# A change to a kernel

A Trainium2 kernel in raw Bass. Each change is traced through the code before it is run; then its result is given, and at the end why.

## The inputs

From the reference program:

~~~python
D_MODEL = 1024
BATCH = 1
SEQ = 256
DEPTH = 2
DEC_BATCH = 8
DEC_SEQ = 8
PAST_LEN = 2048
PAGE_SIZE = 128
A_HEADS = 8
A_HEAD = 64
A_WIDTH = A_HEADS * A_HEAD
LORA_W = 64
LORA_A = 64
LORA_G = 160
SHIFT_W = 3 * A_WIDTH + LORA_W + LORA_A + LORA_G
A_SPLITS = [A_WIDTH, 2 * A_WIDTH, 3 * A_WIDTH, 3 * A_WIDTH + LORA_W, 3 * A_WIDTH + LORA_W + LORA_A]
GN_EPS_A = 64e-5
B_HEADS = 8
B_DK = 64
B_DV = 128
B_QK = B_HEADS * B_DK
B_V = B_HEADS * B_DV
RET_W = 2 * B_QK + 2 * B_V
RET_CHUNK = 128
ROPE_BASE = 10000.0
GN_EPS_B = 1e-5
IN_W = SHIFT_W + RET_W + 2 * D_MODEL
D_FF = -(-8 * D_MODEL // (3 * 256)) * 256
RMS_EPS = 1e-6
kernel_name = 'hybrid_rwkv7_retention_decoder'
_drawn_inputs = setup_inputs
def setup_inputs(seed: int = 0) -> dict:
    key = jax.random.key(seed)
    ks = jax.random.split(key, 32)
    f32 = jnp.float32
    nrm = lambda k, shape, s: jax.random.normal(k, shape, f32) * s
    gain = lambda k, shape: 1.0 + 0.05 * jax.random.normal(k, shape, f32)
    return {
        'x_prompt': nrm(ks[0], (BATCH, SEQ, D_MODEL), 1.0),
        'x_sample': nrm(ks[1], (DEC_BATCH, DEC_SEQ, D_MODEL), 1.0),
        'state_wkv': nrm(ks[2], (DEPTH, DEC_BATCH, A_HEADS, A_HEAD, A_HEAD), 0.1),
        'state_ret': nrm(ks[3], (DEPTH, DEC_BATCH, B_HEADS, B_DK, B_DV), 0.1),
        'state_shift': nrm(ks[4], (DEPTH, DEC_BATCH, SHIFT_W), 1.0),
        'norm_mix_pre': gain(ks[5], (DEPTH, D_MODEL)),
        'w_in': nrm(ks[6], (DEPTH, D_MODEL, IN_W), D_MODEL ** -0.5),
        'mu_shift': jax.random.uniform(ks[7], (DEPTH, SHIFT_W), f32),
        'w0': jax.random.uniform(ks[8], (DEPTH, A_WIDTH), f32, -6.0, 0.0),
        'lora_w_up': nrm(ks[9], (DEPTH, LORA_W, A_WIDTH), 0.5 * LORA_W ** -0.5),
        'a0': nrm(ks[10], (DEPTH, A_WIDTH), 0.3),
        'lora_a_up': nrm(ks[11], (DEPTH, LORA_A, A_WIDTH), 0.5 * LORA_A ** -0.5),
        'lora_g_up': nrm(ks[12], (DEPTH, LORA_G, A_WIDTH), LORA_G ** -0.5),
        'k_k': 0.85 + 0.02 * jax.random.normal(ks[13], (DEPTH, A_WIDTH), f32),
        'k_a': gain(ks[14], (DEPTH, A_WIDTH)),
        'r_k': nrm(ks[15], (DEPTH, A_HEADS, A_HEAD), 0.1),
        'gn_a_gain': gain(ks[16], (DEPTH, A_WIDTH)),
        'gn_a_bias': nrm(ks[17], (DEPTH, A_WIDTH), 0.02),
        'w_out_a': nrm(ks[18], (DEPTH, A_WIDTH, D_MODEL), A_WIDTH ** -0.5),
        'gn_b_gain': gain(ks[19], (DEPTH, B_V)),
        'gn_b_bias': nrm(ks[20], (DEPTH, B_V), 0.02),
        'w_out_b': nrm(ks[21], (DEPTH, B_V, D_MODEL), B_V ** -0.5),
        'w_o': nrm(ks[22], (DEPTH, D_MODEL, D_MODEL), D_MODEL ** -0.5),
        'norm_mix_post': gain(ks[23], (DEPTH, D_MODEL)),
        'norm_ffn_pre': gain(ks[24], (DEPTH, D_MODEL)),
        'w_ffn_gate': nrm(ks[25], (DEPTH, D_MODEL, D_FF), D_MODEL ** -0.5),
        'w_ffn_up': nrm(ks[26], (DEPTH, D_MODEL, D_FF), D_MODEL ** -0.5),
        'w_ffn_down': nrm(ks[27], (DEPTH, D_FF, D_MODEL), D_FF ** -0.5),
        'norm_ffn_post': gain(ks[28], (DEPTH, D_MODEL)),
    }
def setup_inputs(seed=0):
    import zlib
    import numpy as np
    out = dict(_drawn_inputs(seed))
    spreads = {}
    factors = {'gn_a_bias': 3.285, 'gn_b_bias': 2.971}
    for name, (base, spread) in spreads.items():
        noise = np.random.default_rng([zlib.crc32(name.encode()), seed]).standard_normal(out[name].shape)
        drawn = base * np.exp(spread * noise) if base else spread * noise
        out[name] = __import__('jax').numpy.asarray(drawn.astype(out[name].dtype))
    for name, factor in factors.items():
        out[name] = (out[name] * factor).astype(out[name].dtype)
    return out
~~~

## The kernel

This version passes the check below. Parts that the changes do not touch are left out, as marked.

~~~python
import numpy as np
import concourse.bass as bass
from concourse import mybir
from concourse.alu_op_type import AluOpType as ALU
from contextlib import ExitStack
DEPTH, D, KT = 2, 1024, 8
TP, NSEQ, SEQ_S = 256, 8, 8
TS = NSEQ * SEQ_S
T = TP + TS
HP, C = 4, 64
NST = HP + 1
NCHUNK = TP // C
# ... lines 13 to 18 left out
T_ZA, T_QK, T_V, T_GATE, T_GAB = 0, 15, 23, 31, 39
# ... lines 20 to 30 left out
X_GROUP_OF = [i for i, (a, b) in enumerate(X_GROUPS) for _ in range(a, b)]
# ... lines 32 to 35 left out
for _n, _w in (("mix_pre", 8), ("mix_post", 8), ("ffn_pre", 8), ("ffn_post", 8), ("mu", ZA), ("w0", 4), ("a0", 4),
               ("k_k", 4), ("k_a", 4), ("r_k", 4), ("gna_g", 4), ("gna_b", 4), ("gnb_g", 8), ("gnb_b", 8)):
# ... lines 38 to 56 left out
PIECE_AT = {at: (n // 3, THIRDS[n % 3]) for n, at in enumerate((2, 5, 8, 12, 16, 20, 24, 28, 32, 37, 42, 48))}
# ... lines 58 to 70 left out
JOB_AT = {j: i + 1 for i, j in enumerate(JOBS)}
# ... lines 72 to 75 left out
V_AT, A_AT, P_AT = ({op: i + 1 for i, op in enumerate(ops)} for ops in (V_OPS, A_OPS, P_OPS))
SEQ = [("w", 0), ("u", 0), ("ys", 0), ("w", 1), ("u", 1), ("as0", SAMPLE), ("ys", 1), ("w", 2), ("as1", SAMPLE), ("u", 2),
       ("as2", SAMPLE), ("ys", 2), ("as3", SAMPLE), ("w", 3), ("w", SAMPLE), ("u", 3), ("u", SAMPLE), ("ys", 3), ("y", SAMPLE),
       ("s0", SAMPLE), ("s1", SAMPLE), ("s2", SAMPLE), ("s3", SAMPLE)]
# ... lines 80 to 84 left out
TAIL = [("gate", 0), ("s", 0), ("mean", 0), ("mean", 1), ("s", 1), ("gate", 1), ("s", 2), ("mean", 2), ("mean", 3), ("gate", 2),
        ("var", 0), ("var", 1), ("s", 3), ("var", 2), ("var", 3)]
BONUS_AFTER = [("as0", SAMPLE), ("as1", SAMPLE), ("as2", SAMPLE), ("as3", SAMPLE)]
TAIL_USES = [n for n in TAIL if n[0] not in ("s", "gate")]
SEQ_AT = {n: i + 1 for i, n in enumerate(SEQ)}
EVAC = [q for n in SEQ if n[0] not in ("as0", "as1", "as2") for q in ([("state", n[1]), n] if n[0] == "ys" else [n])]
EVAC_AT = {n: i + 1 for i, n in enumerate(EVAC)}
# ... lines 92 to 94 left out
OPS_AT = {n: i + 1 for i, n in enumerate(OPS)}
# ... lines 96 to 99 left out
BESIDE = {("u", 0): [("y'", 0), ("s'", 0)], ("as0", SAMPLE): [("w'", SAMPLE)], ("as1", SAMPLE): [("y'", SAMPLE)]}
for _c in range(1, NCHUNK):
    BESIDE |= {("ys", _c - 1): [("w'", _c)], ("w", _c): [("s'", _c)], ("u", _c): [("y'", _c)]}
# ... lines 103 to 109 stand in the diff
    ACT = mybir.ActivationFunctionType
    AX = mybir.AxisListType
    ctx = ExitStack()
    with ctx:
        def sb(name, cols, dt=F32):
            return ctx.enter_context(nc.sbuf_tensor(name, [128, cols], dt))
# ... lines 116 to 118 left out
        def at(name, kb, cols, dt=F32):
            assert kb * KB + cols * 4 <= 126 * KB
            return nc.alloc_sbuf_tensor_at(name, [128, cols], dt, offset=int(arena_base + kb * KB))
# ... lines 122 to 125 left out
        h_hi, h_lo = sb("h_hi", 8 * T + 64, F32R), sb("h_lo", 8 * T + 64, F32R)
# ... lines 127 to 136 left out
        sig, cs, p_in, p_prev, p_inv, a_gate, kk, tmp4 = (at(n, 5 * i, 4 * T) for i, n in enumerate(
            ("sig", "cs", "p_in", "p_prev", "p_inv", "a_gate", "kk", "tmp4")))
        xt, makt, e_sq, m_sq = (at(n, 5 * i, 1280) for i, n in enumerate(("xt", "makt", "e_sq", "m_sq")))
# ... lines 140 to 148 left out
        g_a, bonus = at("g_a", 99, 1280), at("bonus", 104, 1280)
# ... lines 150 to 158 left out
        w_v, s_v, w_vs = (at(n, kb, 256) for n, kb in (("w_v", 94), ("s_v", 95), ("w_vs", 96)))
        v_exp, u_exp = [at("v_exp0", 20, 256), at("v_exp1", 21, 256)], [at("u_exp0", 22, 256), at("u_exp1", 23, 256)]
        y_a, sq_a = at("y_a", 70, 1280), at("sq_a", 75, 1280)
# ... lines 162 to 170 left out
        v_sum, cross_sum = [at("v_sum0", 49.5, 5), at("v_sum1", 49.625, 5)], at("cross_sum", 49.75, 1)
        kdk, kexp = at("kdk", 90, 256), at("kexp", 91, 256)
# ... lines 173 to 179 stand in the diff
        tmp1 = at("tmp1", 106, T)
# ... lines 181 to 186 stand in the diff
        opened = dense + core[3:5]
        banks = core + [dense[2], dense[0], dense[1]]
# ... lines 189 to 200 left out
        def many(n, *names, unit=1):
            return [Signal(name, n, unit) for name in names]
# ... lines 203 to 212 left out
        dve_step, = many(DVE_STEPS, "dve_step")
        pool_step, = many(POOL_STEPS, "pool_step")
# ... lines 215 to 234 left out
        bonus_in, bonus_out, ya_ready = many(HP, "bonus_in", "bonus_out", "ya_ready")
        ret_upd_evac, = many(2 * HP, "ret_upd_evac")
        lora_done, lora_evac = many(12, "lora_done", "lora_evac")
# ... lines 238 to 244 stand in the diff
        round_v, = many(len(V_OPS), "round_v")
        round_a, = many(len(A_OPS), "round_a")
# ... lines 247 to 252 left out
        act_step, = many(ACT_STEPS, "act_step")
        seq_ops, = many(len(OPS), "seq_ops")
        rotated, = many(8, "rotated")
# ... lines 256 to 259 left out
        var_b, yb_high, yb_ready, m_ready = many(8, "var_b", "yb_high", "yb_ready", "m_ready")
        v_summed, v_centred, squared_b, root_b, yb_done = many(HP, "v_summed", "v_centred", "squared_b", "root_b", "yb_done")
# ... lines 262 to 291 left out
        def ch(t, c, lo=0, hi=T):
            return t[:, c * T + lo:c * T + hi]
# ... lines 294 to 318 left out
        ident, blk, pick, ones = (fx[:, o:o + 128] for o in (F_ID, F_BLK, F_PICK, F_ONES))
        i2 = fx[:, F_I2:F_I2 + C]
        def vec_of(layer):
            def vec(name, c, n=1):
                o = layer * NPV + PV[name][0] + c
                return pv[:, o:o + n]
# ... lines 325 to 343 left out
        def _(sp):
# ... lines 345 to 348 left out
            for i in range(4):
                cols = slice(2 * i * T, (2 * i + 2) * T)
                sp.dma_start(x[:, cols], x_t[:, cols]).then_inc(x_loaded[i], 16)
# ... lines 352 to 364 left out
            for i, (lo, hi) in enumerate(X_GROUPS):
# ... lines 366 to 369 left out
        def _(pool):
            def plus_one(t, s):
                return pool.tensor_tensor(pairs(t, s, C), pairs(t, s, C), bc(i2, 1, 4), ALU.add)
            def by_seq(t):
                return t.rearrange("p m (s t) -> p m s t", s=NSEQ)
            pool.memset(h_hi[:, 8 * T:].bitcast(F32), 0.0).then_inc(pad_ready, 1)
            pool.memset(h_lo[:, 8 * T:].bitcast(F32), 0.0).then_inc(pad_ready, 1)
            pool.wait_ge(fixed_loaded, 16)
            for layer in range(DEPTH):
# ... lines 379 to 403 left out
                steps = [0]
                def link(ins):
                    steps[0] += 1
                    ins.then_inc(pool_step.sem, 1)
                def rotate(i):
                    if i in (0, HP):
                        both = cos_sin[:, :].rearrange("p (a t) -> p a t", a=2)
                        link(pool.tensor_tensor(both, both, bc(root[:, :], 1, 2), ALU.mult))
                        pool.wait_ge(*pool_step(layer, steps[0]))
                    link(pool.tensor_tensor(ch(qk_rot, i), ch(qk_rot, i), cos_sin[:, T:2 * T], ALU.mult))
                    link(pool.tensor_tensor(rot_tmp[:, :], ch(qk_raw, i), cos_sin[:, 0:T], ALU.mult))
                    pool.wait_ge(*pool_step(layer, steps[0]))
                    pool.tensor_tensor(ch(qk_rot, i), ch(qk_rot, i), rot_tmp[:, :], ALU.add).then_inc(rotated.sem, 1)
                    pool.wait_ge(*rotated(layer, i + 1))
# ... lines 418 to 423 left out
                for h in range(HP):
                    s3 = s0_st[:, h * 512:(h + 1) * 512].rearrange("p (s c) -> p s c", s=NSEQ)
# ... lines 426 to 437 stand in the diff
                        pool.wait_ge(*seq_done(layer, SEQ_AT["s3", SAMPLE]))
                    elif hp >= 2:
                        pool.wait_ge(*mixed(layer, hp - 1))
                    sums = v_sum[hp % 2]
                    pool.tensor_tensor(v_cent[hp % 2][:, 0:512].rearrange("p (b h d) -> p b h d", b=2, h=2), v_pair(hp),
# ... lines 443 to 454 stand in the diff
            act.dma_start(pv[:, :].rearrange("p (d n) -> p d n", d=DEPTH), pvec.rearrange("d p n -> p d n")).then_inc(vec_loaded, 16)
            act.dma_start(fx[:, :], fixed).then_inc(fixed_loaded, 16)
# ... lines 457 to 467 left out
            def high_all(upto):
                while made[0] <= min(upto, DEPTH * NT - 1):
# ... lines 470 to 473 left out
                    act.activation(w_hi[n % RING][:, :], w_raw[n % RING][:, :], ACT.Copy).then_inc(hi_ready.sem, 1)
                    made[0] += 1
            def open_x(layer, k, gain, ready):
                for c in range(KT):
                    ready(c)
                    act.activation(ch(h_hi, c), ch(x, c), ACT.Copy, scale=vec_of(layer)(gain, c)).then_inc(h_high.sem, 1)
                    act.activation(ch(sq8, c), ch(x, c), ACT.Square).then_inc(x_squared.sem, 1)
# ... lines 481 to 490 left out
            for layer in range(DEPTH):
                vec = vec_of(layer)
                def high(upto, base=layer * NT):
                    high_all(base + upto)
                steps = [0]
                def inverse_root(dst, src, scale, bias=0.0):
                    steps[0] += 1
                    tables(LN_EXP)
                    act.activation(dst, src, ACT.Ln, bias=bias, scale=scale).then_inc(act_step.sem, 1)
                    act.wait_ge(*act_step(layer, steps[0]))
                    return act.activation(dst, dst, ACT.Exp, scale=-0.5)
                def eps(i):
                    return fx[:, F_EPS + i:F_EPS + i + 1]
                def norm_root(k):
                    act.wait_ge(*sum_done(layer, k))
                    inverse_root(root[:, :], core[0][:, 0:T], 1.0 / D, eps(0)).then_inc(rooted.sem, 1)
                def x_root(k):
                    act.wait_ge(*x_partial(layer, k))
                    act.activation(acc[:, :], core[0][:, 0:T], ACT.Copy).then_inc(x_parted.sem, 1)
# ... lines 510 to 512 left out
                    inverse_root(root[:, :], core[0][:, 0:T], 1.0 / D, eps(0)).then_inc(x_rooted.sem, 1)
# ... lines 514 to 523 left out
                def lora_out(n):
# ... lines 525 to 527 left out
                    if i < 4:
                        ins = act.activation(ch(sig, i), ps, ACT.Sigmoid, bias=vec("w0", i))
# ... lines 530 to 534 left out
                def keys(_):
                    act.wait_ge(*zs_ready(layer, 7))
                    for i in range(HP):
                        act.activation(ch(kk, i), ch(zs, 3 + i), ACT.Copy, scale=vec("k_k", i)).then_inc(kk_made.sem, 1)
                    act.wait_ge(*kk_made(layer, HP))
                    act.activation(tmp4[:, :], kk[:, :], ACT.Square).then_inc(kk_sq.sem, 1)
# ... lines 541 to 543 left out
                def qk(j):
                    act.wait_ge(*finished(layer, j))
                    high(j + RING)
                    act.activation(ch(qk_raw, j - T_QK), bank(j)[:, 0:T], ACT.Copy).then_inc(dense_evac_a.sem, 1)
# ... lines 548 to 555 left out
                act.activation(p_inv[:, :], cs[:, :], ACT.Exp, scale=DECAY).then_inc(exp_ready.sem, 1)
# ... lines 557 to 562 left out
                def values(j):
# ... lines 564 to 567 left out
                    act.activation(v_f[(j - T_V) % len(v_f)][:, :], bank(j)[:, 0:T], ACT.Copy).then_inc(v_feat.sem, 1)
                for i, slot in enumerate(ROUNDS, 1):
                    for job in map(named, slot.split()):
# ... lines 571 to 574 left out
                        if name == "kt":
                            p128 = round_bank(job)[:, :].rearrange("p (m c) -> p m c", m=4)
                            act.activation(pairs(makt, s, C), ar_of(p128, 0), ACT.Copy)
                            act.activation(pairs(mrk, s, C), ar_of(p128, 1), ACT.Copy).then_inc(round_a.sem, 1)
# ... lines 579 to 581 left out
                        act.activation(to, round_bank(job)[:, 0:256].rearrange("p (m c) -> p m c", m=4), ACT.Copy).then_inc(round_a.sem, 1)
                    if i in PIECE_AT and PIECE_AT[i][1][1] == KT:
                        values(T_V + PIECE_AT[i][0])
                def turned_values(h):
                    act.wait_ge(*v_turned(layer, h + 1))
                    vt = v_tok[:, 0:2048].rearrange("p (b c) -> p b c", b=2)
                    act.activation(vt[:, :, h * 128:(h + 1) * 128], core[4][:, 0:256].rearrange("p (b c) -> p b c", b=2), ACT.Copy)
                    own = slice(C * (h % 2), C * (h % 2) + C)
                    act.activation(v_sample(h // 2)[own], core[4][own, 256:384], ACT.Copy).then_inc(v_tok_ready.sem, 1)
                def aside(name, c):
# ... lines 592 to 594 left out
                    if name == "y'":
                        to = c4(y_a)[:, :, TP:T] if c == SAMPLE else c4(y_a)[:, :, c * C:(c + 1) * C]
# ... lines 597 to 602 left out
                    act.activation(to, ps, ACT.Copy).then_inc(aside_evac.sem, 1)
# ... lines 604 to 621 left out
                act.wait_ge(*rotated(layer, 8))
# ... lines 623 to 630 left out
                for what, i in TAIL:
                    if what == "gate" and i == 0:
                        gates(T_GATE, T_GATE + 1)
                    elif what == "gate":
                        act.wait_ge(*finished(layer, T_GATE + i))
                        high(T_GATE + i + RING)
                    elif what == "mean":
                        act.wait_ge(*cent_a(layer, i + 1))
                        act.activation(ch(sq_a, i), ch(y_a, i), ACT.Square).then_inc(squared_a.sem, 1)
                        tables(LN_EXP)
                    elif what == "var":
                        tables(LN_EXP)
                        act.wait_ge(*var_a(layer, i + 1))
                        act.activation(ch(sq_a, i), core[TAIL_USES.index((what, i)) % 2][:, 0:T], ACT.Ln, bias=eps(1), scale=1.0 / C)\
# ... lines 645 to 647 left out
                act.activation(sq_a[:, :], sq_a[:, :], ACT.Exp, scale=-0.5).then_inc(root_a.sem, 1)
# ... lines 649 to 653 left out
                nxt = T_GATE + 4
                gates(nxt - 1, nxt)
                def roots_b(hp):
# ... lines 657 to 667 stand in the diff
                        if hp:
                            act.wait_ge(*rets_stored[par](layer, hp))
                        act.dma_start(ret_tb[par][:, :], ret_t[layer, 2 * hp + par]).then_inc(rett_loaded[par].sem, 16)
                    if hp:
# ... lines 672 to 678 stand in the diff
                    for par in range(2):
                        act.dma_start(ret_s[layer, 2 * hp + par], ret_tb[par][:, :]).then_inc(rets_stored[par].sem, 16)
                assert nxt == T_WOA
                act.dma_start(ret_p[layer], retp[:, :]).then_inc(retp_stored.sem, 16)
                roots_b(HP - 1)
# ... lines 684 to 690 stand in the diff
                    for c in range(8):
                        high(before(c))
                        g = group0 + c
                        act.wait_ge(*finished(layer, g))
                        act.activation(ch(sq8, c), bank(g)[:, 0:T], ACT.Square).then_inc(y_squared.sem, 1)
                        act.activation(ch(y_out, c), bank(g)[:, 0:T], ACT.Copy, scale=vec(gain, c)).then_inc(dense_evac_a.sem, 1)
# ... lines 697 to 717 left out
                assert steps[0] == ACT_STEPS, steps
# ... lines 719 to 723 left out
        def _(dve):
            def low(layer, n):
                dve.wait_ge(*hi_ready(layer, n + 1))
                r = n % RING
                dve.tensor_tensor(w_lo[r][:, :], w_raw[r][:, :], w_hi[r][:, :].bitcast(F32), ALU.subtract).then_inc(low_made.sem, 1)
            def open_low(layer, c, at, gain):
                dve.wait_ge(*h_high(layer, at + c + 1))
                dve.scalar_tensor_tensor(ch(h_lo, c), ch(x, c), vec_of(layer)(gain, c), ch(h_hi, c).bitcast(F32), ALU.mult, ALU.subtract)\
# ... lines 732 to 741 left out
            for layer in range(DEPTH):
                vec = vec_of(layer)
                steps = [0]
                def link(ins):
                    steps[0] += 1
                    ins.then_inc(dve_step.sem, 1)
                    dve.wait_ge(*dve_step(layer, steps[0]))
                def split(hi, lo, src):
                    link(dve.tensor_copy(hi, src))
                    return dve.tensor_tensor(lo, src, hi.bitcast(F32), ALU.subtract)
                def norm_add(k, added, lows, after=None):
                    for c in range(KT):
                        dve.wait_ge(*y_squared(layer, (k - 1) * KT + c + 1))
                        if 0 < c < KT - 1:
                            ins = dve.tensor_tensor(acc[:, :], ch(sq8, 0) if c == 1 else acc[:, :], ch(sq8, c), ALU.add)
# ... lines 757 to 764 left out
                    done = 0
                    for i, (lo, hi) in enumerate(X_GROUPS):
# ... lines 767 to 769 left out
                        dve.tensor_tensor(xs, xs, y, ALU.add).then_inc(added.sem, 1)
# ... lines 771 to 787 left out
                def shifted(j):
# ... lines 789 to 800 left out
                    dve.scalar_tensor_tensor(ch(zs, j, TP, T).rearrange("p (s t) -> p s t", s=NSEQ), seqs(diff), vec("mu", j), seqs(z),
                        ALU.mult, ALU.add).then_inc(zs_ready.sem, 1)
# ... lines 803 to 812 left out
                dve.tensor_tensor(sig[:, :], cs[:, :], sig[:, :], ALU.subtract).then_inc(cum_ready.sem, 1)
# ... lines 814 to 830 left out
                for i in range(HP):
                    dve.scalar_tensor_tensor(ch(bonus, i), ch(zr, i), vec("r_k", i), ch(zk, i), ALU.mult, ALU.mult).then_inc(bonus_in.sem, 1)
# ... lines 833 to 856 left out
                for i in range(HP):
                    dve.wait_ge(*bonus_sum(layer, i + 1))
                    dve.tensor_tensor(ch(bonus, i), core[i][:, 0:T], ch(zv, i), ALU.mult).then_inc(bonus_out.sem, 1)
# ... lines 860 to 867 left out
                for i, job in ((i, named(t)) for i, slot in enumerate(ROUNDS, 1) for t in slot.split()):
# ... lines 869 to 888 left out
                    else:
                        t = pairs(xt if name == "dt" else x_sq, s, C)
                        dve.tensor_tensor(t, t, p64, ALU.subtract).then_inc(round_v.sem, 1)
# ... lines 892 to 906 left out
                def after_step(step):
# ... lines 908 to 910 left out
                    if name == "w":
                        if c == 0:
                            dve.tensor_copy(h4(w), pv64("w'", c)).then_inc(seq_evac.sem, 1)
                        else:
                            dve.wait_ge(*aside_evac(layer, ASIDE_AT["w'", c]))
                            dve.tensor_tensor(h4(w), pv64("w", c), h4(w_vs if c == SAMPLE else w_v), ALU.add).then_inc(seq_evac.sem, 1)
# ... lines 917 to 920 left out
                    elif name == "ys":
# ... lines 922 to 924 left out
                        if c:
                            link(dve.tensor_tensor(h4(s_st), h4(s_st), h4(s_v), ALU.add))
                            link(dve.tensor_tensor(h4(s_st), h4(s_st), pv64("s", c), ALU.add))
                        else:
                            link(dve.tensor_tensor(h4(s_st), pv64("s", c), h4(s_v), ALU.add))
                        dve.tensor_tensor(h4(s_st), h4(s_st), decay, ALU.mult).then_inc(seq_evac.sem, 1)
                        y = c4(y_a)[:, :, c * C:(c + 1) * C]
                        dve.tensor_tensor(y, y, pv64("y", c), ALU.add).then_inc(seq_evac.sem, 1)
# ... lines 933 to 936 left out
                    elif name == "y":
                        y = c4(y_a)[:, :, TP:T]
                        dve.wait_ge(*aside_evac(layer, ASIDE_AT["y'", c]))
                        link(dve.tensor_tensor(y, y, ar_of(h4(asr, 128), 1), ALU.add))
                        dve.tensor_tensor(y, y, pv64("y", c), ALU.add).then_inc(seq_evac.sem, 1)
                    elif name in ("s0", "s1", "s2", "s3"):
# ... lines 943 to 945 left out
                        for q in range(2):
                            part = st[:, 256 * q:256 * q + 256]
                            link(dve.tensor_tensor(part, part, of_v[q][:, 0:256], ALU.add))
                            ins = dve.tensor_tensor(part, part, of_u[q][:, 0:256], ALU.add)
# ... lines 950 to 953 left out
                def gate_bonus(i):
                    dve.scalar_tensor_tensor(ch(bonus, i), ch(bonus, i), vec("gna_b", i), ch(g_a, i), ALU.add, ALU.mult).then_inc(bonus_gated.sem, 1)
# ... lines 956 to 961 left out
                def gate(j):
                    dve.wait_ge(*finished(layer, j))
                    dve.tensor_tensor(gate_of(j), bank(j)[:, 0:T], root[:, :], ALU.mult).then_inc(dense_evac_v.sem, 1)
                def make_qexp(hp):
                    dve.wait_ge(*rotated(layer, hp + 1))
# ... lines 967 to 970 left out
                def gain_ya(i):
                    dve.wait_ge(*squared_a(layer, i + 1))
                    dve.scalar_tensor_tensor(ch(y_a, i), ch(y_a, i), vec("gna_g", i), ch(g_a, i), ALU.mult, ALU.mult).then_inc(y_gated.sem, 1)
                for what, i in TAIL:
                    if what == "gate":
                        gate(T_GATE + i)
                    elif what == "s":
                        after_step((f"s{i}", SAMPLE))
                    elif what == "mean":
                        ps = core[TAIL_USES.index((what, i)) % 2][:, 0:T]
                        dve.wait_ge(*mean_a(layer, i + 1))
                        dve.scalar_tensor_tensor(ch(y_a, i), ps, -1.0 / C, ch(y_a, i), ALU.mult, ALU.add).then_inc(cent_a.sem, 1)
# ... lines 983 to 992 left out
                gate(T_GATE + 3)
                dve.memset(sts[:, :], 0.0).then_inc(sts_clear.sem, 1)
                dve.wait_ge(*sts_clear(layer, 1))
                def sum_values(hp):
                    sums = v_sum[hp % 2]
                    link(dve.tensor_reduce(sums[:, 0:4].rearrange("p (b h) -> p b h", b=2), v_pair(hp), AX.X, ALU.add))
                    link(dve.tensor_reduce(sums[:, 4:5], v_sample(hp), AX.X, ALU.add))
                    dve.tensor_scalar(sums[:, 0:5], sums[:, 0:5], -1.0 / 128, None, ALU.mult).then_inc(v_summed.sem, 1)
# ... lines 1001 to 1013 stand in the diff
                    ins.then_inc(yb_done.sem, 1)
                dve.wait_ge(*dmask_loaded(layer, 1))
                for hp in range(HP):
                    dve.wait_ge(*scores(layer, hp + 1))
                    link(dve.tensor_reduce(cross_sum[:, :], core[2][:, 384:512], AX.X, ALU.add))
                    link(dve.tensor_scalar(cross_sum[:, :], cross_sum[:, :], -1.0 / 128, None, ALU.mult))
                    link(dve.tensor_scalar(cross[:, :], core[2][:, 384:512], cross_sum[:, 0:1], None, ALU.add))
                    for par in range(2):
                        d = dmask[:, (2 * hp + par) * TP:(2 * hp + par + 1) * TP]
                        own = slice(C * par, C * par + C)
                        s2 = st[:, par * 384:(par + 1) * 384]
                        link(dve.tensor_tensor(s2[:, 0:TP], core[par][:, 0:TP], d, ALU.mult))
                        link(dve.tensor_tensor(s2[:, TP:384], core[par][:, TP:384], d[:, 0:128], ALU.mult))
# ... lines 1027 to 1031 left out
                    for par in range(2):
                        own = slice(C * par, C * par + C)
# ... lines 1034 to 1039 left out
                    dve.wait_ge(*scored(layer, hp + 1))
                    fill = T_GATE + 7 + 5 * hp
                    if hp == 0:
# ... lines 1043 to 1059 stand in the diff
                    dve.wait_ge(*mixed_evac(layer, hp + 1))
                    if hp + 1 < HP:
                        make_qexp(hp + 1)
# ... lines 1063 to 1075 stand in the diff
                    for par in range(2):
                        dve.wait_ge(*rett_loaded[par](layer, hp + 1))
                        for q, of in enumerate((slice(0, 256), slice(256, 512))):
                            ins = dve.scalar_tensor_tensor(ret_tb[par][:, of], ret_tb[par][:, of], GAMMA8[2 * hp + par],
                                                           (core[par], core[3 + par])[q][:, 0:256], ALU.mult, ALU.add)
# ... lines 1081 to 1084 left out
                    gate(nxt + 4)
                    low(layer, fill + 4)
                dve.wait_ge(*gate_ready(layer, T_WOA - T_GATE))
                done = 0
                for g in range(G_WOA, G_WOB):
# ... lines 1090 to 1094 left out
                    if g == G_WOA + 1:
                        finish_yb(HP - 1)
                    if g in (G_WOA, G_WOA + 3, G_WOA + 4):
# ... lines 1098 to 1104 stand in the diff
                for c in range(8):
                    g = G_WOB + c
                    dve.wait_ge(*finished(layer, g))
                    dve.tensor_tensor(tmp1[:, :], bank(g)[:, 0:T], ch(s_gb, c), ALU.mult).then_inc(dense_evac_v.sem, 1)
                    dve.wait_ge(*evacuated_by(layer, g))
                    link(dve.tensor_tensor(tmp1[:, :], tmp1[:, :], ch(s_ga, c), ALU.add))
# ... lines 1111 to 1140 left out
                assert steps[0] == DVE_STEPS, steps
        @block.tensor
        def _(pe):
            pe.wait_ge(fixed_loaded, 16)
            pe.wait_ge(pad_ready, 2)
            for layer in range(DEPTH):
                def mm(out, lhsT, rhs, start=True, stop=True):
                    return pe.matmul(out, lhsT, rhs, start=start, stop=stop)
# ... lines 1149 to 1162 left out
                def tile(j, blocks, act_hi, act_lo, ready=None, end=tile_used):
                    pe.wait_ge(*low_ready(layer, j))
                    for b, g, k, first, last in blocks:
# ... lines 1166 to 1169 left out
                        for n, (w, which) in enumerate(parts(j, b)):
                            ins = mm(bank(g)[:, 0:T], w, ch((act_hi, act_lo)[which], k), first and n == 0, last and n == 2)
# ... lines 1172 to 1175 left out
                def piece(j, lo, hi):
                    tile(j, [(k, j, k, k == 0, k == KT - 1) for k in range(lo, hi)], h_hi, h_lo, end=tile_used if hi == KT else None)
                def plain(j, g, ready=None, act=(h_hi, h_lo)):
                    tile(j, [(k, g, k, k == 0, k == KT - 1) for k in range(KT)], *act, ready=ready)
                def norm_sum(k):
# ... lines 1181 to 1183 left out
                    mm(core[0][:, 0:T], ones, ch(sq8, KT - 1), False, True).then_inc(sum_done.sem, 1)
                def x_sum(k, half):
                    pe.wait_ge(*x_squared(layer, (k - 1) * KT + 4 * half + 4))
# ... lines 1187 to 1191 left out
                def x_pick(k):
                    pe.wait_ge(*x_parted(layer, k))
                    mm(core[0][:, 0:T], pick, acc[:, :]).then_inc(x_summed.sem, 1)
# ... lines 1195 to 1214 left out
                def lora_mm(n):
# ... lines 1216 to 1226 left out
                    else:
                        mm(ps, lora_w[:, 512 + c:512 + c + 128], zs[:, T:2 * T], True, False)
                        if n == len(LORA) - 1:
                            for m in range(8, len(LORA)):
                                rows = slice(32 * (LORA[m] - 8), 32 * (LORA[m] - 8) + 32)
                                mm(core[m % 5][:, 0:T], lora_w[rows, 1024:1152], zs[rows, 2 * T:3 * T], False, True).then_inc(lora_done.sem, 1)
                        return
                    ins.then_inc(lora_done.sem, 1)
                for what, i in ZPLAN:
# ... lines 1236 to 1240 left out
                    elif what == "sum":
                        pe.wait_ge(*kk_sq(layer, 1))
                        pe.wait_ge(*lora_evac(layer, 12))
                        for i in range(HP):
                            mm(core[i][:, 0:T], blk, ch(tmp4, i)).then_inc(kk_sum.sem, 1)
# ... lines 1246 to 1248 left out
                for i in range(HP):
                    pe.wait_ge(*bonus_in(layer, i + 1))
                    mm(core[i][:, 0:T], blk, ch(bonus, i)).then_inc(bonus_sum.sem, 1)
# ... lines 1252 to 1335 left out
                def done(ins):
# ... lines 1337 to 1344 left out
                for name, c in SEQ:
# ... lines 1346 to 1381 left out
                    elif name == "w":
# ... lines 1383 to 1395 left out
                        done(ins)
                    elif name == "u":
# ... lines 1398 to 1401 left out
                        done(ins)
                    elif name in ("ys", "y"):
# ... lines 1404 to 1413 left out
                        done(ins)
# ... lines 1415 to 1419 left out
                def sample_state(h):
# ... lines 1421 to 1427 left out
                    for of, keys, spread, crossed in ((of_v, tk[:, 0:C], v_exp, 1), (of_u, tk[:, C:2 * C], u_exp, 0)):
                        for q in range(2):
                            for half in range(2):
                                rows, to = slice(C * half + 32 * q, C * half + 32 * q + 32), C * (half ^ crossed)
                                ins = mm(of[q][to:to + C, 0:256], keys[rows], spread[h % 2][rows, :])
                    done(ins)
                for what, i in TAIL:
# ... lines 1435 to 1437 left out
                    if what == "gate":
# ... lines 1439 to 1445 left out
                    if what == "mean":
                        if i == 0:
                            evac("y", SAMPLE)
                        mm(ps, blk, ch(y_a, i)).then_inc(mean_a.sem, 1)
                    else:
                        pe.wait_ge(*cent_a(layer, i + 1))
                        mm(ps, blk, ch(sq_a, i)).then_inc(var_a.sem, 1)
                nxt = T_GATE + 4
                plain(nxt - 1, nxt - 1)
                pe.wait_ge(*log_a(layer, HP))
                def fill(n, at):
                    for j in range(at, at + n):
                        plain(j, j)
                    return at + n
# ... lines 1460 to 1466 stand in the diff
                    q, k = ch(qk_rot, hp), ch(qk_rot, 4 + hp)
                    if hp:
                        pe.wait_ge(*ret_upd_evac(layer, 2 * hp))
                    halves_of = [slice(C * par, C * par + C) for par in range(2)]
                    for par, own in enumerate(halves_of):
                        mm(core[par][:, 0:TP], k[own, 0:128], q[own, 0:TP])
                    for par, own in enumerate(halves_of):
                        mm(core[par][:, TP:384], k[own, 128:TP], q[own, 128:TP])
                    for par, own in enumerate(halves_of):
                        mm(core[par][own, 384:448], k[own, TP:T], q[own, TP:T])
# ... lines 1477 to 1484 left out
                    for u in range(2):
                        for j in range(4):
                            of = slice((2 * j + u) * 128, (2 * j + u + 1) * 128)
                            ins = mm(core[2][32 * j:32 * j + 32, 384:512], q_exp[:, (2 * j + u) * 32:(2 * j + u + 1) * 32],
# ... lines 1489 to 1492 left out
                    nxt = fill(FILL[0], nxt)
# ... lines 1494 to 1498 left out
                    for par in range(2):
                        ps, s2 = core[3 + par], st[:, par * 384:(par + 1) * 384]
                        mm(ps[:, 0:TP], vc[par], s2[:, 0:TP], True, False)
                        mm(ps[:, 128:TP], vc[2 + par], s2[:, TP:384], False, True)
                    both = core[3][:, TP:TP + 2 * TS]
                    mm(both, vc[4], sts[:, :], True, False)
                    mm(both, cross[:, :], rc_small[:, hp * 128:(hp + 1) * 128], False, True).then_inc(mixed.sem, 1)
                    nxt = fill(FILL[1], nxt)
                    pe.wait_ge(*mixed_evac(layer, hp + 1))
                    for b in range(2):
                        for par in range(2):
                            mm(core[2][C * par:C * par + C, 0:128], kdk[:, b * 128 + par * C:b * 128 + (par + 1) * C],
                               v_block(2 * hp + par, b), b == 0, b == 1)
                    for q in range(2):
                        for par in range(2):
                            own = slice(C * par + 32 * q, C * par + 32 * q + 32)
                            ins = mm((core[par], core[3 + par])[q][:, 0:256], v_sample(hp)[own], kexp[own, :])
                    ins.then_inc(ret_upd.sem, 1)
                    nxt = fill(FILL[2], nxt)
                assert nxt == T_WOA
                pe.wait_ge(*ret_upd_evac(layer, 2 * HP))
                variances(HP - 1)
                pe.wait_ge(*ya_ready(layer, HP))
                for i in range(4):
                    tile(T_WOA + i, [(4 * half + k, G_WOA + 2 * i + half, k, k == 0, k == 3) for half in range(2)
                                     for k in range(4)], ya_hi, ya_lo)
                opening(T_WOB, G_WOB, yb_ready, 0, [u for u in OPEN_FIRST if u[0] not in ('sum', 'pick')])
# ... lines 1526 to 1530 left out
                def cycle(n, g, k0, last, act, ready=None):
# ... lines 1532 to 1535 left out
                    for one, k in both:
# ... lines 1537 to 1540 left out
                        for m, (w, which) in enumerate(parts(T_GU + n, 4 * (k - k0) + one)):
                            ins = mm(bank(g + one)[:, 0:T], w, ch(act[which], k), k == 0 and m == 0, k == last and m == 2)
# ... lines 1543 to 1599 left out
    for hp in range(HP):
        for par in range(2):
# ... lines 1602 to 1610 left out
    for hp in range(HP):
        rc[:, R_KE + hp * NSEQ:R_KE + (hp + 1) * NSEQ] = np.exp(lg[2 * hp + head] * (SEQ_S - 1.0 - i % SEQ_S))[:, None] / 8 * own_seq
    u, par = np.arange(64) // 32, np.arange(64) % 32 // 16
    rc[:, R_QX:] = (head[:, None] == par[None, :]) & (u[None, :] == np.arange(64)[None, :] % 16 // 8)
    return fixed, rm, trig, rc.astype(f)
def layout(v):
# ... lines 1617 to 1632 left out
    def cols(q):
# ... lines 1634 to 1681 left out
~~~

## The check

Each version is built for the chip and then run in the instruction-level simulator with its race detector on. The run must end, and the outputs must be finite and agree with the reference within bounds. A version can fail by a data race, a semaphore race, a deadlock, NaN or inf, wrong values, a read of memory that it has not written, or a refusal by the build. The simulator fills memory that was never written with NaN and refuses most reads of bytes that still belong to an earlier tile.

## Change 1, to the kernel above

~~~diff
--- before.py
+++ after.py
@@ -103,7 +103,7 @@
 ASIDE = [n for step in SEQ for n in BESIDE.get(step, [])]
 ASIDE_AT = {n: i + 1 for i, n in enumerate(ASIDE)}
 FILL = (2, 2, 1)
-ACT_STEPS, DVE_STEPS, POOL_STEPS = 13, 235, 20
+ACT_STEPS, DVE_STEPS, POOL_STEPS = 13, 243, 18
 def program(nc, x_t, wts, pvec, lora, shift0, fixed, rmask, trig, rconst, wkv_st, ret_d, ret_t,
             y_t, wkv_p, wkv_s, ret_p, ret_s, shift_o):
     F32, F32R = mybir.dt.float32, mybir.dt.float32r
@@ -173,7 +173,8 @@
         ret_tb = [at("ret_t0", 95, 512), at("ret_t1", 97, 512)]
         dmask = at("dmask", 109, R_DQ)
         st, sts, q_exp, cross = at("st", 119, 768), at("sts", 122, 128), at("q_exp", 122.5, 256), at("cross", 123.5, 128)
-        o_b, sq_b = at("o_b", 70, 2560), at("sq_b", 99, 2560)
+        o_pair = [at(f"o_pair{hp}", kb, 2 * T) for hp, kb in enumerate((113.75, 116.25, 92, 70))]
+        sq_pair = [at("sq_pair0", 99, 2 * T), at("sq_pair1", 101.5, 2 * T)]
         m_hi, m_lo = at("m_hi", 0, 8 * T, F32R), at("m_lo", 10, 8 * T, F32R)
         f_hi, f_lo = at("f_hi", 0, FK * T, F32R), at("f_lo", 27.5, FK * T, F32R)
         y_out, sq8 = at("y_out", 85, 8 * T), at("sq8", 95, 8 * T)
@@ -181,6 +182,10 @@
         acc = at("acc", 119, T)
         silu_g = [at("silu_g0", 70, T), at("silu_g1", 72, T)]
         up_g = [at("up_g0", 74, T), at("up_g1", 76, T)]
+        def o_of(i):
+            return o_pair[i // 2][:, i % 2 * T:(i % 2 + 1) * T]
+        def sq_of(i):
+            return sq_pair[i // 2 % 2][:, i % 2 * T:(i % 2 + 1) * T]
         dense = [ctx.enter_context(nc.psum_tensor(f"dense{i}", [128, 512], F32)) for i in range(3)]
         core = [ctx.enter_context(nc.psum_tensor(f"core{i}", [128, 512], F32)) for i in range(5)]
         wide = dense + core[1:5]
@@ -238,7 +243,6 @@
         kk_sum, kk_max, bonus_sum, mean_a, cent_a, squared_a, var_a, log_a = many(
             HP, "kk_sum", "kk_max", "bonus_sum", "mean_a", "cent_a", "squared_a", "var_a", "log_a")
         kk_root, root_a = many(1, "kk_root", "root_a")
-        ya_sum, = many(2, "ya_sum")
         kk_made, bonus_gated, y_gated = many(HP, "kk_made", "bonus_gated", "y_gated")
         k_ready, b_ready = many(1, "k_ready", "b_ready")
         round_done, = many(len(JOBS), "round_done")
@@ -426,12 +430,6 @@
                     pool.tensor_tensor(s3, s3, bc(seq_decay[:, h * NSEQ:(h + 1) * NSEQ], 2, C), ALU.mult).then_inc(old_decayed.sem, 1)
                 for i in range(6, 8):
                     rotate(i)
-                def finish_ya(half):
-                    cols = slice(2 * half * T, (2 * half + 2) * T)
-                    y = y_a[:, cols]
-                    link(pool.tensor_tensor(y, y, sq_a[:, cols], ALU.mult))
-                    pool.wait_ge(*pool_step(layer, steps[0]))
-                    pool.tensor_tensor(y, y, bonus[:, cols], ALU.add).then_inc(ya_sum.sem, 1)
                 for hp in range(HP):
                     pool.wait_ge(*v_summed(layer, hp + 1))
                     if hp == 0:
@@ -443,12 +441,6 @@
                                        bc(sums[:, 0:4].rearrange("p (b h) -> p b h", b=2), 3, 128), ALU.add)
                     pool.tensor_tensor(v_cent[hp % 2][:, 512:640].rearrange("p (a d) -> p a d", a=1),
                                        v_sample(hp).rearrange("p (a d) -> p a d", a=1), bc(sums[:, 4:5], 2, 128), ALU.add).then_inc(v_centred.sem, 1)
-                    if hp == 0:
-                        pool.wait_ge(*root_a(layer, 1))
-                        pool.wait_ge(*bonus_gated(layer, HP))
-                        pool.wait_ge(*y_gated(layer, HP))
-                        finish_ya(0)
-                        finish_ya(1)
                 assert steps[0] == POOL_STEPS, steps
         @block.scalar
         def _(act):
@@ -657,11 +649,11 @@
                     tables(LN_EXP)
                     for par in range(2):
                         act.wait_ge(*var_b(layer, 2 * hp + par + 1))
-                        ins = act.activation(ch(sq_b, 2 * hp + par), core[3 + par][:, 0:T], ACT.Ln, bias=eps(2), scale=1.0 / 128)
+                        ins = act.activation(sq_of(2 * hp + par), core[3 + par][:, 0:T], ACT.Ln, bias=eps(2), scale=1.0 / 128)
                         steps[0] += 1
                         ins.then_inc(act_step.sem, 1)
                     act.wait_ge(*act_step(layer, steps[0]))
-                    s2 = sq_b[:, 2 * hp * T:(2 * hp + 2) * T]
+                    s2 = sq_pair[hp % 2][:, :]
                     act.activation(s2, s2, ACT.Exp, scale=-0.5).then_inc(root_b.sem, 1)
                 for hp in range(HP):
                     for par in range(2):
@@ -672,7 +664,7 @@
                         roots_b(hp - 1)
                     gates(nxt, nxt + FILL[0])
                     act.wait_ge(*mixed_evac(layer, hp + 1))
-                    act.activation(sq_b[:, 2 * hp * T:(2 * hp + 2) * T], o_b[:, 2 * hp * T:(2 * hp + 2) * T], ACT.Square).then_inc(squared_b.sem, 1)
+                    act.activation(sq_pair[hp % 2][:, :], o_pair[hp][:, :], ACT.Square).then_inc(squared_b.sem, 1)
                     gates(nxt + FILL[0], nxt + sum(FILL))
                     nxt += sum(FILL)
                     act.wait_ge(*ret_upd_evac(layer, 2 * hp + 2))
@@ -684,7 +676,7 @@
                 for i in range(8):
                     if i % 2 == 0:
                         act.wait_ge(*yb_done(layer, i // 2 + 1))
-                    act.activation(ch(h_hi, i), ch(o_b, i), ACT.Copy).then_inc(yb_high.sem, 1)
+                    act.activation(ch(h_hi, i), o_of(i), ACT.Copy).then_inc(yb_high.sem, 1)
                     high(T_WOA + 2 + i // 2)
                 high(T_WO + 2 - 1)
                 def project_out(before, after, group0, gain, k):
@@ -1001,13 +993,19 @@
                 dve.wait_ge(*v_tok_ready(layer, 8))
                 sum_values(0)
                 def finish_ya(i):
-                    dve.wait_ge(*ya_sum(layer, i // 2 + 1))
+                    if i == 0:
+                        dve.wait_ge(*root_a(layer, 1))
+                        dve.wait_ge(*bonus_gated(layer, HP))
+                        dve.wait_ge(*y_gated(layer, HP))
+                    y = ch(y_a, i)
+                    link(dve.tensor_tensor(y, y, ch(sq_a, i), ALU.mult))
+                    link(dve.tensor_tensor(y, y, ch(bonus, i), ALU.add))
                     split(ch(ya_hi, i), ch(ya_lo, i), ch(y_a, i)).then_inc(ya_ready.sem, 1)
                 def finish_yb(hp):
                     dve.wait_ge(*root_b(layer, hp + 1))
                     for i in (2 * hp, 2 * hp + 1):
-                        o = ch(o_b, i)
-                        link(dve.scalar_tensor_tensor(o, o, vec("gnb_g", i), ch(sq_b, i), ALU.mult, ALU.mult))
+                        o = o_of(i)
+                        link(dve.scalar_tensor_tensor(o, o, vec("gnb_g", i), sq_of(i), ALU.mult, ALU.mult))
                         if i == 0:
                             dve.wait_ge(*gate_ready(layer, 8))
                         ins = dve.scalar_tensor_tensor(o, o, vec("gnb_b", i), ch(s_gate, i), ALU.add, ALU.mult)
@@ -1043,17 +1041,15 @@
                         low(layer, T_GATE + 6)
                     low(layer, fill)
                     nxt = T_GATE + 4 + sum(FILL) * hp
-                    if hp == 0:
-                        finish_ya(0)
-                        gate(nxt)
-                        finish_ya(1)
-                    else:
-                        gate(nxt)
+                    gate(nxt)
+                    if hp:
                         finish_yb(hp - 1)
                     low(layer, fill + 1)
                     gate(nxt + 1)
                     dve.wait_ge(*mixed(layer, hp + 1))
-                    o2 = o_b[:, 2 * hp * T:(2 * hp + 2) * T].rearrange("p (a t) -> p a t", a=2)
+                    if hp == 0:
+                        dve.wait_ge(*rotated(layer, 8))
+                    o2 = o_pair[hp][:, :].rearrange("p (a t) -> p a t", a=2)
                     for par in range(2):
                         link(dve.tensor_copy(o2[:, par, 0:TP], core[3 + par][:, 0:TP]))
                     dve.tensor_copy(o2[:, :, TP:T], core[3][:, TP:TP + 2 * TS].rearrange("p (a t) -> p a t", a=2)).then_inc(mixed_evac.sem, 1)
@@ -1063,13 +1059,10 @@
                         if hp:
                             dve.wait_ge(*v_centred(layer, hp))
                         sum_values(hp + 1)
-                    if hp == 0:
-                        for i in (2, 3):
-                            finish_ya(i)
-                        dve.wait_ge(*ya_ready(layer, HP))
                     gate(nxt + 2)
                     low(layer, fill + 2)
                     gate(nxt + 3)
+                    finish_ya(hp)
                     low(layer, fill + 3)
                     dve.wait_ge(*ret_upd(layer, hp + 1))
                     link(dve.tensor_copy(retp[:, 128 * hp:128 * (hp + 1)], core[2][:, 0:128]))
@@ -1098,7 +1091,7 @@
                         for _ in range(3 if done < 6 else 2):
                             if done < 8:
                                 dve.wait_ge(*yb_high(layer, done + 1))
-                                dve.tensor_tensor(ch(h_lo, done), ch(o_b, done), ch(h_hi, done).bitcast(F32), ALU.subtract).then_inc(yb_ready.sem, 1)
+                                dve.tensor_tensor(ch(h_lo, done), o_of(done), ch(h_hi, done).bitcast(F32), ALU.subtract).then_inc(yb_ready.sem, 1)
                                 done += 1
                 assert done == 8
                 dve.wait_ge(*evacuated_by(layer, G_WOB - 1))
@@ -1460,7 +1453,7 @@
                 def variances(hp):
                     pe.wait_ge(*squared_b(layer, hp + 1))
                     for par in range(2):
-                        mm(core[3 + par][:, 0:T], ones, ch(sq_b, 2 * hp + par)).then_inc(var_b.sem, 1)
+                        mm(core[3 + par][:, 0:T], ones, sq_of(2 * hp + par)).then_inc(var_b.sem, 1)
                 pe.wait_ge(*rotated(layer, 8))
                 evac("s3", SAMPLE)
                 for hp in range(HP):
~~~

### Trace

1. Hunks in order.
- Step constants: DVE_STEPS 235 to 243, POOL_STEPS 20 to 18.
- `o_b` and `sq_b` become four `o_pair` tiles at 113.75, 116.25, 92 and 70, and two `sq_pair` tiles at 99 and 101.5, each 2*T columns. `o_of` and `sq_of` index them.
- Signal `ya_sum` goes.
- Pool loses `finish_ya` and its waits on `root_a`, `bonus_gated` and `y_gated`.
- ACT: `roots_b`, the Square and the `h_hi` copy use the new names.
- DVE: `finish_ya` does the multiply and add itself; `finish_yb` uses the new names; `finish_ya(hp)` comes once per head pair; `o2` lies in `o_pair[hp]` after a new wait on `rotated(layer, 8)`; the wait on `ya_ready(layer, HP)` goes; `h_lo` reads `o_of`.
- PE: `variances` reads `sq_of`.

2. Step counts. Pool's removed `finish_ya` had one `link` and ran for two halves, so 20 - 2 = 18. On DVE the new `finish_ya` adds two links, four times: 235 + 8 = 243. The `link` inside `split` was there already. Both constants agree.

3. Sizes. T = 256 + 64 = 320, so 4*T columns take 5120 bytes. Neighbours such as `sig` and `cs` are spaced by `5 * i`, which fits a KB of 1024. A pair tile has 640 columns, 2560 bytes, 2.5 KB. Ranges:
- `o_pair0` 113.75 to 116.25
- `o_pair1` 116.25 to 118.75
- `o_pair2` 92 to 94.5
- `o_pair3` 70 to 72.5
- `sq_pair0` 99 to 101.5
- `sq_pair1` 101.5 to 104

All end below 126.

4. Who else lives at 113.75 to 118.75 during the retention loop? `dmask = at("dmask", 109, R_DQ)` starts at 109. R_DQ's value is left out, but the reads bound it: `d = dmask[:, (2 * hp + par) * TP:(2 * hp + par + 1) * TP]`. With hp = 3, par = 1 the slice is columns 1792 to 2048. The tile therefore holds at least 2048 fp32 columns, 8192 bytes, and covers 109 to 117. `o_pair0` begins 4.75 KB in, at column 1216, and ends at column 1856. `o_pair1` begins at column 1856 and covers the rest to 2048. `st` at 119 is clear of both.

5. Are those mask columns still needed when they are overwritten? The loop by hand:
- hp = 0 reads columns 0 to 512. After `dve.wait_ge(*mixed(layer, hp + 1))` the copies into `o2` write all 640 columns of `o_pair0`, which replaces mask columns 1216 to 1856.
- hp = 1 reads 512 to 1024, still intact. `finish_yb(0)` rewrites `o_pair0` in place, then `o2` fills `o_pair1`, replacing 1856 to 2048.
- hp = 2, par 0 reads 1024 to 1280, of which the last 64 columns are now retention output; `d[:, 0:128]` is columns 1024 to 1152 and intact. par 1 reads 1280 to 1536, all replaced.
- hp = 3, par 0 reads 1536 to 1792, all replaced; par 1 reads 1792 to 2048, replaced by pieces of both pairs.

6. Could the mask be reloaded in between? The only printed wait is `dve.wait_ge(*dmask_loaded(layer, 1))`, before the loop, with count 1 per layer. Nothing in the loop waits for a second load. In the unchanged layout `o_b` was at 70 to 80 and `sq_b` at 99 to 109, so the mask survived. Here it does not.

7. What does the damage do? `link(dve.tensor_tensor(s2[:, 0:TP], core[par][:, 0:TP], d, ALU.mult))` multiplies scores by decay-and-causality factors. For heads 5 to 7 these are group outputs of an unrelated head pair instead, nonzero also where the causal mask should have zeros. The products go through `mm(ps[:, 0:TP], vc[par], s2[:, 0:TP], True, False)` into the mixed output. The later variance rescaling cannot restore a different mixture. Half of the eight heads are touched, and `y_t` depends on them through w_out_b. The values are ordinary finite numbers.

8. Might a race be reported first? The `o2` writes and the `dmask` reads are both on DVE. The `link` waits complete the par copies before the next instruction, and hp = 1 waits on `mixed_evac` after the sample copy; `finish_yb` writes are followed by further linked instructions and `yb_done`. By hp = 2 the overwritten bytes are settled. Layer 1's mask load against layer 0's readers of `o_pair0` (`act.activation(ch(h_hi, i), o_of(i), ...)`) depends on lines that are left out; no fault can be shown there. The `rotated(layer, 8)` wait covers Pool's rotation buffers, whose addresses are also left out.

9. `sq_pair` reuse. Square for hp writes `sq_pair[hp % 2]` after `mixed_evac(layer, hp + 1)`. The last reader of that slot is `finish_yb(hp - 2)`, which DVE ran in iteration hp - 1. At hp = 2, slot 0 was read by `finish_yb(0)` in iteration 1, before `mixed_evac` 3. PE's `variances` reads precede `root_b` through `var_b`. Slot 0 also lies on `g_a`, 99 to 104; its readers `gate_bonus` and `gain_ya` come earlier on DVE than `mixed_evac` 1. Ordered.

10. `o_pair3` at 70 to 72.5 lies on chunks 0 and 1 of `y_a`. `finish_ya(0)` and `finish_ya(1)` ran in iterations 0 and 1, and `finish_ya(3)` uses chunk 3 at 73.75 to 75. `o_pair2` sits above `kexp` (91 to 92) and below `ret_tb` at 95; it touches `w_v` at 94, whose use ended with the sequence phase. No fault in those.

11. Removed Pool waits. `root_a`, `bonus_gated` and `y_gated` are now waited by DVE before `finish_ya(0)`; each chunk's multiply and add are linked. PE still waits `ya_ready(layer, HP)`, and four increments come. None of the three waited signals needs a later DVE instruction on the printed lines, so no cycle appears. The operands are fp32 SBUF on DVE, legal.

12. Weighing. The overwrite of `dmask` by `o_pair0` and `o_pair1` is certain on every schedule, in both layers, and is ordered and finite. A race on the next layer's mask load is only possible, on unseen lines. The forecast is completion with outputs that miss the reference.

Verdict before the run: it gives wrong values (chance of passing: 4 in 100).

### Result

The version read memory that it had not written, or went out of bounds.

~~~text
RuntimeError: Attempt to read data for sbuf tensor dmask_121 (id: 100) accessed memory that's potentially conflicting with
  - o_pair0_126 (line 121, 
~~~

## Trying a fix

Steps 4 to 6 found this fault. The message names `dmask_121` (id: 100) as the tensor read and `o_pair0_126` as the conflicting tile; line 121 belongs to the latter's entry, where the message is cut. A repair can place `o_pair0` and also `o_pair1` off the bytes of `dmask` while the mask is live.

~~~diff
--- before.py
+++ after.py
@@ -174,6 +174,6 @@
         dmask = at("dmask", 109, R_DQ)
         st, sts, q_exp, cross = at("st", 119, 768), at("sts", 122, 128), at("q_exp", 122.5, 256), at("cross", 123.5, 128)
-        o_pair = [at(f"o_pair{hp}", kb, 2 * T) for hp, kb in enumerate((113.75, 116.25, 92, 70))]
-        sq_pair = [at("sq_pair0", 99, 2 * T), at("sq_pair1", 101.5, 2 * T)]
+        o_pair = [at(f"o_pair{hp}", kb, 2 * T) for hp, kb in enumerate((101.5, 92, 75, 70))]
+        sq_pair = [at("sq_pair0", 99, 2 * T)] * 2
         m_hi, m_lo = at("m_hi", 0, 8 * T, F32R), at("m_lo", 10, 8 * T, F32R)
         f_hi, f_lo = at("f_hi", 0, FK * T, F32R), at("f_lo", 27.5, FK * T, F32R)
~~~

No output pair touches the mask now. `finish_yb(hp - 1)` reads the squares before `mixed_evac(layer, hp + 1)`, so one square tile serves all pairs and frees 101.5 for `o_pair0`. `o_pair2` takes `sq_a` chunks 0 and 1, used up by iteration 1. Step counts stay. The remaining risk is an unprinted tile at 92 to 94.5, now written one iteration earlier, or a second fault hidden by the first. A pass is likely. Chance of passing: 82 in 100.

The patched version passed the check.

The run confirms that the new places for the pairs pass; the patched version was not run on a chip. The patch cures the fault and gives up the change's second square tile. The kept wait on `rotated(layer, 8)` adds no order, since PE waits for it before the loop and DVE waits for `mixed`. That 92 to 94.5 is free one iteration earlier was a guess at left-out lines; the pass found no conflict. Keeping one square tile was not tested apart from the moves.

## Why change 1 failed

The deciding rule is the check's own: most reads of bytes that another tile has since taken are refused, before any output is compared. Before the change `o_b` at 70 to 80 kept the retention output off the mask. A chip would be harmed, though not run: no printed line reloads the mask inside the loop, so decay factors would be replaced by retention outputs, giving finite wrong scores.

The trace in hindsight. The forecast of wrong values was wrong, though steps 4 to 6 reached the cause. The error lies in step 12, which took the finite values that step 7 follows to the output for the outcome of the check, and weighed only a race against them. Step 7 describes what a chip would compute if the mask is not reloaded. The check's text says that the simulator "refuses most reads of bytes that still belong to an earlier tile". Here the reader and the last writer use different names, so the read itself is stopped and no value is compared. The check's text with `at("dmask", 109, R_DQ)` and `at(f"o_pair{hp}", kb, 2 * T)` showed this before the run.

Step 5 holds on recount for the slices `d`. Step 9 put the readers of `g_a` before `mixed_evac` by their place on DVE alone, without quoting a wait; the patched version puts `o_pair0` on part of `g_a`, and its run faulted nothing there.

To carry over. When a change moves a buffer onto bytes of another named tile, check whether any later instruction, in the same loop trip or a later one, reads those bytes under the old name before they are written again under it; this checker refuses most such reads before wrong values can be compared.
